# A change to a kernel

A Trainium2 kernel in raw Bass. Each change is traced through the code before it is run; then its result is given, and at the end why.

## The inputs

From the reference program:

~~~python
D_MODEL = 1024
BATCH = 1
SEQ = 512
DEPTH = 1
CHUNK = 64
Q_BLOCK = 128
EPS = 1e-6
NEG_INF = -1e30
N_ATTN_HEADS = 8
HEAD_DIM = D_MODEL // (2 * N_ATTN_HEADS)
V_HEAD_DIM = 2 * HEAD_DIM
QK_WIDTH = N_ATTN_HEADS * 2 * HEAD_DIM
ATTN_WIDTH = N_ATTN_HEADS * V_HEAD_DIM
D_RNN = (5 * D_MODEL) // 4
RNN_BLOCK = 64
N_RNN_BLOCKS = D_RNN // RNN_BLOCK
CONV_WIDTH = 4
RG_C = 8.0
N_BRANCH = 2
IN_SPLITS = (QK_WIDTH, 2 * QK_WIDTH, 2 * QK_WIDTH + ATTN_WIDTH,
             2 * QK_WIDTH + ATTN_WIDTH + D_RNN, 2 * QK_WIDTH + ATTN_WIDTH + 2 * D_RNN)
IN_COLS = 2 * QK_WIDTH + ATTN_WIDTH + 2 * D_RNN + N_BRANCH * D_MODEL
PEER_HEADS = 8
PEER_N_KEYS = 128
PEER_N_EXPERTS = PEER_N_KEYS ** 2
PEER_QDIM = 256
PEER_HALF = PEER_QDIM // 2
PEER_TOPK = 16
PEER_BLOCK = 128
MEM_LEN = 256
HEAD_DIM_2 = 64
ATTN_WIDTH_2 = D_MODEL // 2
N_Q_HEADS = ATTN_WIDTH_2 // HEAD_DIM_2
N_KV_HEADS = N_Q_HEADS // 4
Q_PER_KV = N_Q_HEADS // N_KV_HEADS
WINDOW = 128
BLOCK = 128
def setup_inputs(seed=0):
    out = dict(first_inputs(seed))
    for name, value in second_inputs(seed + 1).items():
        if name != "x":
            out[name + "_2"] = value
    return out
def setup_inputs(seed=0):
    import zlib
    import numpy as np
    out = dict(_drawn_inputs(seed))
    spreads = {}
    factors = {'b_gate': 4.836,
     'q_norm_g': 3.118,
     'k_norm_g': 2.879,
     'lambda_k2': 5.692,
     'subln_g': 2.781,
     'b_rg_a': 8.0,
     'b_rg_x': 8.0,
     'g_ffn1_2': 2.948,
     'g_mix_2': 3.229,
     'g_q_2': 8.0,
     'g_k_2': 8.0,
     'sinks_2': 200.0,
     'b_dw_2': 17.972,
     'g_conv_ln_2': 17.658,
     'b_conv_ln_2': 44.163,
     'g_mem_2': 8.0,
     'g_mq_2': 8.0,
     'g_mk_2': 8.0,
     'g_ffn2_2': 3.291}
    for name, (base, spread) in spreads.items():
        noise = np.random.default_rng([zlib.crc32(name.encode()), seed]).standard_normal(out[name].shape)
        drawn = base * np.exp(spread * noise) if base else spread * noise
        out[name] = jnp.asarray(drawn.astype(out[name].dtype))
    for name, factor in factors.items():
        out[name] = (out[name] * factor).astype(out[name].dtype)
    return out
~~~

## The kernel

This version passes the check below. Parts that the changes do not touch are left out, as marked.

~~~python
from contextlib import ExitStack
import concourse.bass as bass
from concourse import mybir
F32 = mybir.dt.float32
F32R = mybir.dt.float32r
BF16 = mybir.dt.bfloat16
U32 = mybir.dt.uint32
I32 = mybir.dt.int32
ALU = mybir.AluOpType
ACT = mybir.ActivationFunctionType
AX_X = mybir.AxisListType.X
T = 512
# ... lines 13 to 30 left out
NP = _cols()
# ... lines 32 to 55 left out
    for step in peer_order():
# ... lines 57 to 63 left out
        for half in range(2):
# ... lines 65 to 79 left out
    def __init__(self, sem, step=1):
        self.sem, self.step, self.n, self.at = sem, step, 0, {}
    def up(self, *names):
        self.n += self.step
        for name in names:
            self.at[name] = self.n
        return self.sem
class Blank:
    def then_inc(self, sem, n):
        return self
# ... lines 90 to 95 left out
class Waits:
    def __init__(self, eng, units):
        self.eng, self.seen, self.units, self.j = eng, {}, units, 0
    def wait_ge(self, signal, name):
        counting = not self.eng
        v = name if isinstance(name, int) else signal.at.get(name, 0) if counting else signal.at[name]
        if v > self.seen.get(id(signal), 0) and not counting:
            self.seen[id(signal)] = v
            self.eng.wait_ge(signal.sem, v)
    def unit(self, name, i):
        j = self.j
        assert self.units[j][:2] == (name, i), (self.units[j], name, i)
        self.j += 1
        return j
def f(ap):
    return ap.bitcast(F32)
def attention_order():
    out, ready, past, o_wait = [], {}, {"scores": -1, "values": -1}, []
    def proj():
        for h in range(8):
            out.append(("q0", h))
            yield
            out.append(("q1", h))
            while past["scores"] < h - 2:
                yield
            out.append(("qraw", h))
            yield
            out.append(("k0", h))
            yield
            out.append(("k1", h))
            yield
            ors = tuple(o_wait)
            o_wait.clear()
            out.append(("v0", h))
            yield
            out.append(("v1", h, ors))
            ready[h] = 1
            yield
            while past["values"] < h - 2:
                yield
            out.append(("vraw", h, ors))
            yield
            out.append(("rows", h))
            ready[h] = 2
            yield
# ... lines 141 to 147 stand in the diff
        if 1 <= n <= 32:
            out.append(("weigh", n - 1))
        next(side, None)
        if n < 32:
            while ready.get(n // 4, 0) < 1:
                next(side)
            out.append(("scores", n))
# ... lines 155 to 160 stand in the diff
                next(side)
            out.append(("values", n - 2))
            if (n - 2) % 4 == 3:
                past["values"] = h
# ... lines 165 to 171 stand in the diff
    def u(n):
        nonlocal s
        for _ in range(min(n, 1024 - s)):
            out.append(("u", s))
            s += 1
# ... lines 177 to 180 left out
    for n, step in enumerate((("top", 0, 0), ("top", 0, 1), ("cand", 0), ("best", 0), ("pick", 0, 0), ("pick", 0, 1), ("share", 0))):
        out.append(step + ((0, 2),))
        u((4, 4, 8, 8, 4, 4, 8)[n])
    for h in range(8):
        bs = (0 if h else 2, 4)
        for c in range(2):
            if h < 7:
                out.append(("pq", h + 1, c))
# ... lines 189 to 205 stand in the diff
        out.append(("rows", q))
    for q in range(16):
        if q + 3 < 16:
            out.append(("rows", q + 3))
# ... lines 210 to 220 left out
def mixer_unit(step, late=False):
    what, at = step[0], 1 if late else 0
    if what in ("v2", "u0", "ug0"):
        return "w_in2", {"v2": 5, "u0": 6, "ug0": 8}[what], 1024
    if what == "proj" and step[2] == at:
# ... lines 226 to 229 left out
    if what == "early" and step[2] == at:
        return "w_out2", step[1], 1024
    return None
def mixer_order():
    out, queries, mem, projected, held, rows = [], {0}, set(), set(), set(), set()
    bank = {("q", 0): (1, None), ("qs", 0): (1, ("q", 0)), ("qt", 0): (1, ("qs", 0))}
    before = {0: "kt", 1: ("qt", 0), 4: "ug0"}
    past, turn = {"scores": -1, "taps": 0}, [0]
    def take(x):
# ... lines 239 to 244 left out
        bank[x] = (b, before[b])
        before[b] = x
# ... lines 247 to 249 left out
    def fill():
        for x in (("q", 1), "u1", "ug1", ("q", 2), 0, ("q", 3), 1, ("q", 4), 2, ("q", 5), 3):
# ... lines 252 to 257 left out
            while not take(x):
                yield
            for p in range(3):
                out.append(("proj", x, p))
# ... lines 262 to 271 left out
        while 3 not in rows or 5 not in queries:
            yield
        for m in range(3):
            while m == 2 and "cs2" not in bank or not take(("o2", m)):
                yield
            for p in range(2):
                out.append(("early", m, p))
                yield
        while ("cparts",) not in out:
            yield
# ... lines 282 to 287 stand in the diff
                yield
# ... lines 289 to 294 stand in the diff
            done(("qs", i))
            yield
            out.append(("qscale", i))
            yield
            if i < 4:
                while not take(("qt", i)):
# ... lines 301 to 305 left out
                yield
# ... lines 307 to 313 stand in the diff
                done(("ms", c))
                yield
                while not take(("mr", c)):
# ... lines 317 to 323 left out
        while past["taps"] < 3 or ("cj", 29) not in out:
# ... lines 325 to 327 left out
        while not take("cs1"):
# ... lines 329 to 334 left out
        while not take("cs2"):
# ... lines 336 to 345 left out
    taps = iter([("c0",)] + [("cj", j) for j in range(30)])
    def tap():
        step = next(taps, None)
# ... lines 349 to 354 stand in the diff
    for n in range(26):
        if n < 24:
            i = n // 4
            while i not in queries or (i > 3 and i - 4 not in mem):
# ... lines 359 to 371 left out
        for row in late:
            out.append(("low", row))
            rows.add(row)
# ... lines 375 to 382 left out
    for step in taps:
# ... lines 384 to 386 left out
    for g in (side, beside):
        for _ in g:
            pass
    return out, bank
def build(nc, a, out):
    with ExitStack() as ctx:
        signals = []
        def signal(name, step=1):
            signals.append(Signal(ctx.enter_context(nc.semaphore(name)), step))
            return signals[-1]
# ... lines 397 to 404 left out
        NRAW, NW = 5, 5
        raw_t, _ = at("raw", NRAW * 1024, F32)
        whl_t, _ = at("whl", NW * 2048, F32R)
        X_t, _ = at("X", 4096, F32)
        H_t, h_off = at("H", 8192, F32R)
        GA_t, _ = at("GA", 8192, F32, offset=h_off)
        S_t, s_off = at("S", 16384, F32R)
        ST_t, _ = at("ST", 16384, F32, offset=s_off)
        scr_t, scr_off = at("scr", 10 * 512, F32)
        scr_r, _ = at("scr_r", 10 * 512, F32R, offset=scr_off)
        pad_t, pad_off = at("pad", 2 * 544, F32)
        pad_r, _ = at("pad_r", 2 * 544, F32R, offset=pad_off)
        place_t, _ = at("place", 512, I32, offset=pad_off)
        cst_t, _ = at("cst", NC_, F32)
        prm_t, _ = at("prm", NP, F32)
        cos_t, _ = at("rope", 1024, F32)
        idb_t, _ = at("idb", 128, BF16, size=2)
        m2b_t, _ = at("m2b", 256, BF16, size=2)
        m1b_t, _ = at("m1b", 64, BF16, size=2)
        sm_t, _ = at("sm", 256, F32)
        su_t, _ = at("su", 256, U32)
        assert pos[0] <= nc.sbuf_usable_end
        pb = ctx.enter_context(nc.psum_tensor("pb", [128, 4096], F32))
        bank = [pb[:, 512 * i:512 * i + 512] for i in range(8)]
# ... lines 429 to 435 left out
        ident, ones, blk, iota = cst(C_ID, 128), cst(C_ONE, 128), cst(C_BLK, 128), cst(C_IOTA, 128)
        perm, invf, eps, eps2, hpi = cst(C_PERM, 128), cst(C_INVF, 1), cst(C_EPS, 1), cst(C_EPS2, 1), cst(C_HPI, 1)
        def cut(ap, n, w=512):
            return [ap[:, w * k:w * k + w] for k in range(n)]
        X = cut(X_t, 8)
# ... lines 441 to 443 left out
        ST = ST_t[:, :]
        units = unit_order()
        unit_at = {u[:2]: j for j, u in enumerate(units)}
# ... lines 447 to 456 left out
        prod, act, dve, pool = signal("pe_products"), signal("act_results"), signal("dve_results"), signal("pool_results")
        w_hi, w_lo = signal("weight_high_parts"), signal("weight_low_parts")
        w_in = [signal(f"weights_landed{i}", 16) for i in range(NRAW)]
        x_in = [signal(f"x_landed{i}", 16) for i in range(4)]
        cst_in, prm_in, lam_in = signal("constants_landed", 16), signal("parameters_landed", 16), signal("lambdas_landed", 16)
        pos_in, mem_in = signal("positions_landed", 16), [signal(f"memory_landed{i}", 16) for i in range(4)]
        gate_out = [signal(f"gate_stored{i}", 16) for i in range(3)]
        gate_in = [signal(f"gate_landed{i}", 16) for i in range(4)]
# ... lines 465 to 471 stand in the diff
        ga_in = [signal(f"acts_and_weights_landed{i}", 16) for i in range(4)]
        x_out = signal("result_stored", 16)
# ... lines 474 to 480 left out
        oh, ol, ohf, olf = cut(S_t, 8), cut(S_t[:, 4096:8192], 8), cut(ST_t, 8), cut(ST_t[:, 4096:8192], 8)
# ... lines 482 to 488 left out
        gh, gl, first_q = oh, ol, (sum_sq, one_sq)
        o_root = [scr[8]] * 7 + [scr[7]]
# ... lines 491 to 528 left out
        yh, yl, yhf, ylf = cut(S_t, 8), cut(S_t[:, 4096:8192], 8), cut(ST_t, 8), cut(ST_t[:, 4096:8192], 8)
# ... lines 530 to 569 left out
        def tensor(eng, e):
# ... lines 571 to 575 left out
            def linear(j, o, hh, hl, ready, done, ks=range(8), kk=8, n=T, start=True, stop=True):
                q.wait_ge(w_lo, j + 1)
                for k in ks:
                    q.wait_ge(dve, ready[k])
                    c = slice(128 * k, 128 * k + 128)
                    last = triple(o[:, 0:n], whi(j)[:, c], wlo(j)[:, c], hh[k], hl[k],
                                  start and k == 0, stop and k == kk - 1)
                if k == kk - 1:
                    last.then_inc(prod.up(("w", j), done), 1)
# ... lines 585 to 595 left out
            def sum_of(tag):
                q.wait_ge(pool, ("sq", tag))
                e.matmul(bank[7], ones, sum_sq, start=True, stop=True, skip_group_check=True).then_inc(
# ... lines 599 to 629 left out
            def recurrence():
# ... lines 631 to 661 left out
                begun = [q.unit("w_brr", 2 * m + 1) for m in range(3)]
# ... lines 663 to 670 left out
            def first_attention():
                for step in attention:
# ... lines 673 to 679 left out
                    elif what == "k0":
                        if h:
                            q.wait_ge(act, ("gate_raw", h - 1))
# ... lines 683 to 686 left out
                    elif what == "k1":
                        q.wait_ge(act, ("q_sq", h))
                        e.matmul(bank[0], blk, qkf[h % 2][0], start=True, stop=True, skip_group_check=True).then_inc(
                            prod.up(("qs", h)), 1)
                        linear(jk, bank[1], Hh, Hl, h1, ("k", h), range(4, 8))
                    elif what == "v0":
# ... lines 693 to 696 left out
                        e.matmul(bank[1], blk, qkf[h % 2][2], start=True, stop=True, skip_group_check=True).then_inc(
                            prod.up(("ks", h)), 1)
                        linear(jv, bank[0], Hh, Hl, h1, None, range(2, 5))
                    elif what == "v1":
                        before = ("k_ln", h)
                        for o in step[2]:
                            q.wait_ge(act, before)
                            q.wait_ge(act, ("o_sq", o))
                            e.matmul(bank[1], ones, ohf[o], start=True, stop=True, skip_group_check=True).then_inc(
                                prod.up(("os", o)), 1)
                            before = ("o_ln", o)
                        linear(jv, bank[0], Hh, Hl, h1, ("v", h), range(5, 8))
                    elif what == "rows":
# ... lines 710 to 713 left out
                        last.then_inc(prod.up(("rows", h)), 1)
                    elif what == "g0":
                        q.wait_ge(act, ("k_ln", h))
                        q.wait_ge(act, before)
                        jg = q.unit("w_in", 44 + h)
                        linear(jg, bank[1], Hh, Hl, h1, None, range(4))
                    elif what == "g1":
                        linear(jg, bank[1], Hh, Hl, h1, ("gate", h), range(4, 8))
                    elif what == "scores":
# ... lines 723 to 725 left out
                        if n > 1:
                            q.wait_ge(act, ("exp", n - 2))
# ... lines 728 to 733 left out
                        for x, y, start in ((q_h, k_h, True), (q_h, k_l, False), (q_l, k_h, False)):
                            for c, b in enumerate(b2):
                                r = slice(64 * c, 64 * c + 64)
                                e.matmul(b[:, 0:keys], x[r, t], y[r, 0:keys], start=start, stop=False, skip_group_check=True)
                        for b in b2:
                            last = e.matmul(b[:, keys - 64:keys], idb_t[:, :], m1b_t[:, :], start=False, stop=True,
                                            skip_group_check=True)
# ... lines 741 to 752 left out
                    elif what == "values":
# ... lines 754 to 756 left out
                        if qb == 0:
                            q.wait_ge(act, ("o_sq", h - 1) if h else ("x_sig", 9))
                        for k in range(qb + 1):
                            c = slice(128 * k, 128 * k + 128)
                            last = triple(obank[:, 128 * qb:128 * qb + 128], vv[h % 2][0][:, c], vv[h % 2][1][:, c],
# ... lines 762 to 781 stand in the diff
                    elif m == 1:
                        q.wait_ge(act, before_out)
                    else:
                        q.wait_ge(dve, ("x", "1", m - 2))
                    linear(q.unit("w_out", m), bank[m % 2], mh, ml, [("merged", k) for k in range(8)], ("out", m))
            before_out = ("o_ln", 7)
            def experts():
                q.wait_ge(act, ("o_sq", 7))
                h2 = [("h", "2", k) for k in range(8)]
                ju = None
                for step in choice:
                    what = step[0]
                    if what == "u":
# ... lines 795 to 801 left out
                        linear(ju, bank[i % 2], Hh, Hl, h2, ("u", i), (k,))
                    elif what == "pq":
                        h, c = step[1:]
                        n = 2 * h + c
# ... lines 806 to 812 stand in the diff
                            q.wait_ge(dve, ("pq", n - 2))
                            linear(j, bank[pq_bank[c]], Hh, Hl, h2, ("pq", n))
                    elif what == "sk":
# ... lines 816 to 820 left out
                        q.wait_ge(dve, ("top", n - 2) if n > 1 else ("bra", 7))
# ... lines 822 to 833 left out
                    elif what == "g":
# ... lines 835 to 839 left out
                        last = e.matmul(bank[gbank[n % 4]][:, c], hot2[n % 4][:, c], hot1[n % 4][:, c], start=True, stop=True,
                                        skip_group_check=True)
                        if k % 4 == 3:
                            last.then_inc(prod.up(("g", n)), 1)
                for g in range(16):
                    w = wac[g % 2]
                    for half in range(2):
                        for p in range(4):
                            j = q.unit("pv", (2 * g + half) * 4 + p)
                            q.wait_ge(w_lo, j + 1)
                            q.wait_ge(dve, ("wact", g, p))
                            for i in range(2):
                                for d in range(4):
                                    m = 4 * half + d
# ... lines 854 to 863 left out
                                    if (g, p, i) == (15, 3, 1):
                                        q.wait_ge(dve, ("tail", 63))
# ... lines 866 to 906 left out
            def mixer():
# ... lines 908 to 919 left out
                def empty(x):
                    b, before = mixbank[x]
                    if before:
                        q.wait_ge(*mixed_out(before))
                    return bank[b]
                jx = {}
                for step in mixing:
# ... lines 927 to 930 left out
                    elif what == "u0":
                        q.wait_ge(act, ("mk_sq", 1))
                        linear(q.unit("w_in2", 6), bank[3], Hh, Hl, hx, ("u2", 0))
                    elif what == "ug0":
                        q.wait_ge(act, ("mv_raw", 0))
                        linear(q.unit("w_in2", 8), bank[4], Hh, Hl, hx, ("ug2", 0))
                    elif what == "kroot":
                        q.wait_ge(act, "k2_sq")
                        e.matmul(bank[0], blk, khf, start=True, stop=True, skip_group_check=True).then_inc(prod.up("ks2"), 1)
                    elif what == "kturn":
                        q.wait_ge(act, "k2_ln")
                        q.wait_ge(dve, "k2_scaled")
                        e.matmul(bank[0], perm, klf, start=True, stop=True, skip_group_check=True).then_inc(
# ... lines 944 to 950 left out
                    elif what == "proj":
# ... lines 952 to 956 left out
                        linear(jx[x], bank[mixbank[x][0]], Hh, Hl, hx, done, (range(3), range(3, 6), range(6, 8))[p])
# ... lines 958 to 971 left out
                    elif what == "early":
                        m, p = step[1:]
                        if p == 0:
# ... lines 975 to 981 stand in the diff
                        q.wait_ge(act, ("mq_sq", i))
                        e.matmul(b, blk, qdf[i % 2][0], start=True, stop=True, skip_group_check=True).then_inc(
                            prod.up(("mqs", i)), 1)
                    elif what == "qturn":
                        i = step[1]
                        b = empty(("qt", i))
                        q.wait_ge(dve, ("mq_scaled", i))
                        e.matmul(b, perm, qdf[i % 2][1], start=True, stop=True, skip_group_check=True).then_inc(
                            prod.up(("mqt", i)), 1)
                    elif what == "mroot":
# ... lines 992 to 994 left out
                        e.matmul(b[:, 0:256], blk, mkhf[c], start=True, stop=True, skip_group_check=True).then_inc(
# ... lines 996 to 1004 left out
                    elif what == "csum1":
                        b = empty("cs1")
                        q.wait_ge(dve, ("cv", 29))
                        e.matmul(b, ones, ylf[4], start=True, stop=False, skip_group_check=True)
                        q.wait_ge(act, "c_raw")
                        e.matmul(b, ones, ylf[5], start=False, stop=True, skip_group_check=True).then_inc(
                            prod.up("csum1"), 1)
                    elif what == "csum2":
                        b = empty("cs2")
                        q.wait_ge(act, ("c_sq", 1))
                        e.matmul(b, ones, yhf[4], start=True, stop=False, skip_group_check=True)
                        e.matmul(b, ones, yhf[5], start=False, stop=True, skip_group_check=True).then_inc(
                            prod.up("csum2"), 1)
                    elif what == "scores":
                        n = step[1]
                        i, qb = n // 4, n % 4
                        first, _, key = mix_from(n)
# ... lines 1022 to 1032 left out
                        for x, y in ((0, k_h), (0, k_l), (1, k_h)):
                            for c in range(2):
                                r = slice(64 * c, 64 * c + 64)
                                last = e.matmul(both[:, c, first:256], qd[i % 2][x][r, t], y[r, k], start=x == 0 and y is k_h,
                                                stop=x == 1 and i > 3, skip_group_check=True)
                        for c in range(2) if i < 4 else ():
                            last = e.matmul(both[:, c, first:256], idb_t[:, :], m2b_t[:, first:256], start=False, stop=True,
                                            skip_group_check=True)
# ... lines 1041 to 1050 left out
                    elif what == "values":
                        n = step[1]
                        first, _, key = mix_from(n)
# ... lines 1054 to 1065 left out
                for m in range(8):
                    b, before = out_bank[m]
# ... lines 1068 to 1074 stand in the diff
            experts()
            ffn("3")
            mixer()
            ffn("5")
        def scalar(eng, e):
# ... lines 1080 to 1090 left out
            def copy(o, x):
                return e.activation(o, x, ACT.Copy)
            def split(upto):
                while hi_done[0] < min(upto, len(units)):
# ... lines 1095 to 1101 left out
            def root(name, src, r, width, sum_of, gain=1.0, bias=None):
                ln, rs = name
                q.wait_ge(prod, sum_of)
                run(ACT.Ln, r, src, scale=gain / width, bias=eps if bias is None else bias).then_inc(act.up(ln), 1)
                q.wait_ge(act, act.n)
                run(ACT.Exp, r, r, scale=-0.5).then_inc(act.up(rs), 1)
# ... lines 1108 to 1110 left out
            def norm(tag, sq, r, b, hi, mid=lambda: None, free=()):
                mid()
                root((("ln", tag), ("rstd", tag)), b, r, D, ("sums", tag))
# ... lines 1114 to 1205 left out
                        weights("w_brr", 2 * m)
                    weights("w_brr", 2 * m + 1)
# ... lines 1208 to 1214 stand in the diff
                        q.wait_ge(prod, ("q", h))
# ... lines 1216 to 1218 left out
                    elif what == "k1":
                        q.wait_ge(dve, ("q", h - 1) if h else ("m", 7))
                        root((("q_ln", h), ("q_r", h)), bank[0], scr[6], 64, ("qs", h))
# ... lines 1222 to 1224 left out
                    elif what == "v0":
# ... lines 1226 to 1229 left out
                        root((("k_ln", h), ("k_r", h)), bank[1], scr[7], 64, ("ks", h))
                        q.wait_ge(dve, ("k_scaled", h))
                        copy(qk[i][2], qkf[i][3]).then_inc(act.up(("k_hi", h)), 1)
                    elif what == "v1":
                        for o in step[2]:
                            q.wait_ge(dve, ("o", o - 1) if o else 0)
                            root((("o_ln", o), ("o_r", o)), bank[1], o_root[o], 128, ("os", o), 1.0 / 0.64, eps2)
                    elif what == "vraw":
# ... lines 1238 to 1241 left out
                        for o in step[2]:
                            q.wait_ge(dve, ("o_scaled", o))
                            copy(oh[o], olf[o]).then_inc(act.up(("o_hi", o)), 1)
                    elif what == "rows":
                        q.wait_ge(prod, ("rows", h))
                        copy(vv[i][0], bank[0]).then_inc(act.up(("v_hi", h)), 1)
                    elif what == "g1":
# ... lines 1249 to 1251 left out
                        copy(scr[9], bank[1]).then_inc(act.up(("gate_raw", h)), 1)
                    elif what == "scores":
# ... lines 1254 to 1264 left out
                        last.then_inc(act.up(("exp", n)), 1)
# ... lines 1266 to 1272 left out
                    elif what == "values" and step[1] % 4 == 3:
                        h = step[1] // 4
                        q.wait_ge(prod, ("values", step[1]))
# ... lines 1276 to 1287 stand in the diff
                    q.wait_ge(gate_in[m % 4], ("gate", 8 + m))
                    run(ACT.Sigmoid, s, s, bias=prm("b_gate", m)).then_inc(act.up(("agate", m)), 1)
                    weights("w_bra", m)
# ... lines 1291 to 1298 left out
            def experts():
                norm("2", scr, scr[8], bank[7], Hh, lambda: split(unit_at["w_pq", 0] + NW - 1))
# ... lines 1301 to 1392 left out
            def mixer():
# ... lines 1394 to 1407 left out
                for step in mixing:
                    what = step[0]
                    unit = mixer_unit(step)
                    if unit and step[:2] == ("early", 2):
# ... lines 1412 to 1418 left out
                    elif what == "kroot":
                        root(("k2_ln", "k2_r"), bank[0], scr[7], 64, "ks2")
# ... lines 1421 to 1442 left out
                    elif what == "qraw":
# ... lines 1444 to 1448 left out
                        copy(qdf[i % 2][1], b)
# ... lines 1450 to 1456 stand in the diff
                        q.wait_ge(dve, ("mq_turned", i) if i < 4 else ("mq_scaled", i))
# ... lines 1458 to 1464 stand in the diff
                        q.wait_ge(prod, ("mr", c))
                        copy(mvh[c], bank[mixbank["mr", c][0]][:, 0:256]).then_inc(act.up(("mv_hi", c)), 1)
                        q.wait_ge(dve, ("mk_scaled", c))
# ... lines 1468 to 1475 left out
                    elif what == "csum2":
                        root(("c_ln", "c_r"), bank[mixbank["cs2"][0]], scr[6], 256, "csum2")
                    elif what == "cscale":
# ... lines 1479 to 1481 left out
                        for c in range(2):
                            q.wait_ge(act, ("c_silu", c))
                            copy(yh[4 + c], ylf[4 + c]).then_inc(act.up(("y_hi", 4 + c)), 1)
                    elif what == "soft":
                        n = step[1]
                        first, end, _ = mix_from(n)
# ... lines 1488 to 1502 left out
                    elif what == "mixed":
# ... lines 1504 to 1508 left out
                        if n % 4 == 3:
                            q.wait_ge(act, ("mixed", n))
                            copy(yh[row], ylf[row]).then_inc(act.up(("y_hi", row)), 1)
# ... lines 1512 to 1523 left out
        def vector(eng, e):
            q, lo_done = Waits(eng, units), [0]
            def then(inst, *names):
                inst.then_inc(dve.up(*names), 1)
                q.wait_ge(dve, dve.n)
            def tt(o, x, y, op):
                return e.tensor_tensor(o, x, y, op)
# ... lines 1531 to 1670 left out
            def scaled_o(heads):
                for o in heads:
                    q.wait_ge(act, ("o_r", o))
                    stt(olf[o], olf[o], prm("subln_g"), o_root[o], ALU.mult, ALU.mult).then_inc(dve.up(("o_scaled", o)), 1)
                    q.wait_ge(act, ("o_hi", o))
                    tt(ol[o], olf[o], f(oh[o]), ALU.subtract).then_inc(dve.up(("o", o)), 1)
# ... lines 1677 to 1683 left out
                    then(stt(mx, mx, 0.125, sink, ALU.mult, ALU.max))
                    ts(nm, mx, -1.0, ALU.mult).then_inc(dve.up(("mmax", n)), 1)
# ... lines 1686 to 1692 stand in the diff
                        q.wait_ge(act, ("q_r", h))
                        stt(qkf[i][1], qkf[i][1], prm("q_norm_g"), scr[6], ALU.mult, ALU.mult).then_inc(dve.up(("q_scaled", h)), 1)
# ... lines 1695 to 1701 left out
                    elif what == "vraw":
                        scaled_o(step[2])
                    elif what == "rows":
# ... lines 1705 to 1710 left out
                    elif what == "weigh":
# ... lines 1712 to 1715 left out
                        q.wait_ge(act, ("exp", n))
# ... lines 1717 to 1720 left out
                    elif what == "turn":
                        n = step[1]
                        keys = 128 * (n % 4 + 1)
                        q.wait_ge(act, ("turn_hi", n))
# ... lines 1725 to 1738 stand in the diff
                for m in range(8):
                    weights("w_out", m)
# ... lines 1741 to 1757 left out
            def experts():
                norm("2", X, gains("norm2_g"), scr, scr[8], Hh, Hl)
                q.wait_ge(prod, ("out", 7))
                for step in choice:
# ... lines 1762 to 1842 left out
                    elif what == "rows":
                        n = step[1]
                        if n == 4:
                            q.wait_ge(tail_in, "lists")
# ... lines 1847 to 1857 left out
                for g in range(16):
                    for half in range(2):
                        for p in range(4):
                            weights("pv", (2 * g + half) * 4 + p)
                            if half == 0 and g < 15:
# ... lines 1863 to 1869 stand in the diff
                            tt(X[m][:, t], X[m][:, t], bank[m][:, t], ALU.add).then_inc(dve.up(("pv", g, m)), 1)
                            if g == 15 and m > 4:
                                gained("3", m - 1, "g_ffn1_2", Hh, Hl, ("h", "3", m - 1))
# ... lines 1873 to 1879 stand in the diff
                    q.wait_ge(row_in[j % 4], ("row", j))
                    if j == 0:
                        ts(tail_sum, tail_row[0], w, ALU.mult).then_inc(dve.up(("tail", 0)), 1)
                    else:
                        q.wait_ge(dve, ("tail", j - 1))
                        stt(tail_sum, tail_row[j % 4], w, tail_sum, ALU.mult, ALU.add).then_inc(dve.up(("tail", j)), 1)
# ... lines 1886 to 1896 left out
            def ffn(tag):
                f_ = "1" if tag == "3" else "2"
                beside = before_mixer() if tag == "3" else iter(())
                for gi in range(4):
# ... lines 1901 to 1914 left out
                    if gi:
                        for m in range(8):
# ... lines 1917 to 1920 left out
                            if gi > 1:
                                next(beside, None)
# ... lines 1923 to 1941 left out
            def mixer():
# ... lines 1943 to 1951 left out
                for step in mixing:
# ... lines 1953 to 2027 left out
                    elif what == "cparts":
                        for c in range(2):
                            q.wait_ge(act, ("y_hi", 4 + c))
                            tt(yl[4 + c], ylf[4 + c], f(yh[4 + c]), ALU.subtract).then_inc(dve.up(("y", 4 + c)), 1)
                    elif what == "soft":
                        n = step[1]
                        first, end, _ = mix_from(n)
# ... lines 2035 to 2057 left out
                    elif what == "low":
                        row = step[1] if step[1] < 4 else step[1] + 2
                        q.wait_ge(act, ("y_hi", row))
                        tt(yl[row], ylf[row], f(yh[row]), ALU.subtract).then_inc(dve.up(("y", row)), 1)
                for m in range(8):
                    if m > 2:
                        weights("w_out2", m)
                    q.wait_ge(prod, ("out2", m))
# ... lines 2066 to 2070 left out
            def by_position(x, s, b, turned, sin_done, done, before=None):
                q.wait_ge(prod, turned)
                if before:
                    q.wait_ge(dve, before)
# ... lines 2075 to 2085 left out
        def gpsimd(eng, e):
# ... lines 2087 to 2116 left out
            q.wait_ge(tail_in, "lists")
            q.wait_ge(dve, "experts")
# ... lines 2119 to 2127 stand in the diff
                    q.wait_ge(dve, ("tail", j - 4))
                e.indirect_dma_start(tail_row[j % 4], None, a["pv_rows"],
# ... lines 2130 to 2137 left out
        def sync(eng, e):
            q, loaded = Waits(eng, units), [0]
            def load(upto):
                while loaded[0] < min(upto, len(units)):
# ... lines 2142 to 2195 left out
            def first_attention():
                for step in attention:
# ... lines 2198 to 2202 left out
                    elif what == "g1":
                        q.wait_ge(act, ("gate_raw", h))
# ... lines 2205 to 2319 left out
        def _(eng):
            sync(eng, eng)
        @block.scalar
        def _(eng):
            scalar(eng, eng)
        @block.vector
        def _(eng):
            vector(eng, eng)
        @block.gpsimd
        def _(eng):
            gpsimd(eng, eng)
        @block.tensor
        def _(eng):
# ... lines 2333 to 2362 left out
    d["w_bra"] = tiles(z["w_br_attn"][0])
# ... lines 2364 to 2437 left out
~~~

## The check

Each version is built for the chip and then run in the instruction-level simulator with its race detector on. The run must end, and the outputs must be finite and agree with the reference within bounds. A version can fail by a data race, a semaphore race, a deadlock, NaN or inf, wrong values, a read of memory that it has not written, or a refusal by the build. The simulator fills memory that was never written with NaN and refuses most reads of bytes that still belong to an earlier tile. The race detector takes semaphore waits and drains, with what follows from them, as order. Queue order serves between TensorE's matmuls and transposes, except in the row-tile case below; on another engine it does not order a compute instruction's write after an earlier compute instruction's read, whatever the distance. It also counts as data races, when nothing orders them, two engines on one PSUM bank and 32-partition quadrant, reads included; two matmuls from different row tiles of one tiling mode into one bank and quadrant; and two Pool instructions in which different Q7 cores both read or both write the same 16 partitions, the cores being counted from each operand's start partition. A wait on an engine's compute instruction covers its earlier compute instructions. Most reads of SBUF or PSUM bytes last written under another tensor's name are refused, padding included.

## Change 1, to the kernel above

~~~diff
--- before.py
+++ after.py
@@ -141,7 +141,14 @@
             out.append(("g0", h))
             yield
             out.append(("g1", h))
-    side = proj()
+        while 6 not in o_wait:
+            yield
+        yield
+        out.append(("last", 6))
+    side, begun = proj(), iter([(m, ks) for m in range(3) for ks in ((0, 3), (3, 6))] + [(m, (6, 7)) for m in range(3)])
+    def begin(n):
+        for _ in range(n):
+            out.append(("begin",) + next(begun))
     for n in range(34):
         if n >= 2:
             out.append(("turn", n - 2))
@@ -155,6 +162,8 @@
             if n % 4 == 3:
                 past["scores"] = n // 4
         next(side, None)
+        if n > 30:
+            begin(n - 30 if n < 33 else 1)
         if n >= 2:
             h = (n - 2) // 4
             while ready[h] < 2:
@@ -165,7 +174,9 @@
                 o_wait.append(h)
     for _ in side:
         pass
-    out.append(("last", tuple(o_wait)))
+    begin(2)
+    out.append(("last", 7))
+    begin(3)
     return out
 def peer_order():
     out, s = [], 0
@@ -189,17 +200,17 @@
             out.append(("top", h, c, bs))
             if h < 7:
                 out.append(("lo", h + 1, c))
-            u(8 + 8 * c)
+            u(8 + 8 * c if h else 8)
         for c, step in enumerate(("cand", "best")):
             out.append((step, h, bs))
             if h < 7:
                 out.append(("sk", h + 1, c))
-            u(8)
+            u(8 if h else 8 * c)
         for c in range(2):
             out.append(("pick", h, c, bs))
-            u(8)
+            u(8 if h else 8 * c)
         out.append(("share", h, bs))
-        u(8)
+        u(24 if h == 7 else 8 if h else 0)
     out.append(("over",))
     u(8)
     for q in range(3):
@@ -282,6 +293,11 @@
         for m in range(3):
             out.append(("early", m, 2))
             yield
+        while 4 not in rows:
+            yield
+        for m in range(3):
+            out.append(("early", m, 3))
+            yield
     def chain():
         for i in range(1, 6):
             while ("q", i) not in projected or past["scores"] < i - 2:
@@ -289,6 +305,8 @@
             out.append(("qraw", i))
             done(("q", i))
             yield
+            if i in (2, 3):
+                yield
             while not take(("qs", i)):
                 yield
             out.append(("qroot", i))
@@ -307,7 +325,7 @@
             out.append(("qparts", i))
             queries.add(i)
             yield
-            for c in range(2) if i == 1 else ():
+            for c in (i - 2,) if i in (2, 3) else ():
                 while not take(("ms", c)):
                     yield
                 out.append(("mroot", c))
@@ -349,6 +367,7 @@
         if step:
             out.append(step)
     side, beside, late = fill(), chain(), []
+    next(side)
     def more():
         next(side, None)
         next(beside, None)
@@ -465,7 +484,7 @@
         spilled = [signal(f"acts_stored{i}", 16) for i in range(3)]
         zeroed = signal("table_of_weights_cleared", 16)
         put_in = [signal(f"shares_added{i}", 16) for i in range(3)]
-        tail_in, picked = signal("last_tokens_lists_landed", 16), signal("last_tokens_acts_landed", 16)
+        tail_in, picked = signal("last_tokens_lists_landed", 16), [signal(f"last_tokens_acts_landed{i}", 16) for i in range(2)]
         row_in = [signal(f"rows_of_second_table_landed{i}", 16) for i in range(4)]
         gd_in = [signal(f"first_weights_landed{i}", 16) for i in range(4)]
         g_out = [signal(f"shares_stored{i}", 16) for i in range(2)]
@@ -762,20 +781,22 @@
                                           dts[n % 2][0][:, c], dts[n % 2][1][:, c], k == 0, k == qb)
                         last.then_inc(prod.up(("values", n)), 1)
                     elif what == "last":
-                        before = ("gate_raw", 7)
-                        for o in step[1]:
-                            q.wait_ge(act, before)
-                            q.wait_ge(act, ("o_sq", o))
-                            e.matmul(bank[1], ones, ohf[o], start=True, stop=True, skip_group_check=True).then_inc(
-                                prod.up(("os", o)), 1)
-                            before = ("o_ln", o)
+                        q.wait_ge(act, ("gate_raw", 7) if h == 6 else ("o_ln", 6))
+                        q.wait_ge(act, ("o_sq", h))
+                        e.matmul(bank[1], ones, ohf[h], start=True, stop=True, skip_group_check=True).then_inc(
+                            prod.up(("os", h)), 1)
+                    elif what == "begin":
+                        m, ks = step[1:]
+                        if ks[0] == 0:
+                            q.unit("w_bra", m)
+                            q.wait_ge(act, ("exp", 30) if m < 2 else ("exp", 31))
+                        linear(unit_at["w_bra", m], bank[2 + m], oh, ol, [("o", k) for k in range(8)], None, range(*ks))
             def merge():
                 for m in range(8):
-                    if m < 2:
-                        q.wait_ge(act, ("exp", 30))
-                    else:
-                        q.wait_ge(dve, ("bra", m - 2))
-                    linear(q.unit("w_bra", m), bank[2 + m % 2], oh, ol, [("o", h) for h in range(8)], ("bra", m))
+                    if m > 2:
+                        q.wait_ge(dve, ("bra", m - 3))
+                    linear(q.unit("w_bra", m) if m > 2 else unit_at["w_bra", m], bank[2 + m % 3], oh, ol,
+                           [("o", h) for h in range(8)], ("bra", m), range(8) if m > 2 else range(7, 8))
                 for m in range(8):
                     if m == 0:
                         q.wait_ge(dve, ("v", 7))
@@ -806,7 +827,7 @@
                         j = q.unit("w_pq", n)
                         if n == 0:
                             q.unit("w_pq", 1)
-                            q.wait_ge(dve, ("bra", 6))
+                            q.wait_ge(dve, ("bra", 7))
                             q.wait_ge(dve, ("turned", 31))
                             two(j, (bank[pq_bank[0]], bank[pq_bank[1]]), gh, gl, [("g", "2", k) for k in range(8)], (("pq", 0), ("pq", 1)), "2")
                         else:
@@ -975,7 +996,7 @@
                             jx["out", m] = q.unit("w_out2", m)
                             empty(("o2", m))
                         linear(jx["out", m], bank[mixbank["o2", m][0]], yh, yl, [("y", k) for k in range(8)], None,
-                               range(2 * p, 2 * p + 2))
+                               range(2 * p, 2 * p + 2 - p // 3))
                     elif what == "qroot":
                         i = step[1]
                         b = empty(("qs", i))
@@ -1068,7 +1089,7 @@
                     if before:
                         q.wait_ge(*before)
                     j = jx["out", m] if m < 3 else q.unit("w_out2", m)
-                    linear(j, bank[b], yh, yl, [("y", k) for k in range(8)], ("out2", m), range(6, 8) if m < 3 else range(8))
+                    linear(j, bank[b], yh, yl, [("y", k) for k in range(8)], ("out2", m), range(7, 8) if m < 3 else range(8))
             recurrence()
             first_attention()
             merge()
@@ -1208,7 +1229,7 @@
             def first_attention():
                 for step in attention:
                     what, h = step[0], step[1]
-                    i = h % 2 if what != "last" else 0
+                    i = h % 2
                     if what in ("q0", "k0", "v0", "g0"):
                         weights("w_in", {"q0": 0, "k0": 8, "v0": 16, "g0": 44}[what] + h)
                     if what == "qraw":
@@ -1276,12 +1297,10 @@
                         copy(olf[h], obank)
                         run(ACT.Square, ohf[h], obank).then_inc(act.up(("o_sq", h)), 1)
                     elif what == "last":
-                        for o in step[1]:
-                            q.wait_ge(dve, ("o", 5))
-                            root((("o_ln", o), ("o_r", o)), bank[1], o_root[o], 128, ("os", o), 1.0 / 0.64, eps2)
-                        for o in step[1]:
-                            q.wait_ge(dve, ("o_scaled", o))
-                            copy(oh[o], olf[o]).then_inc(act.up(("o_hi", o)), 1)
+                        q.wait_ge(dve, ("o", 5))
+                        root((("o_ln", h), ("o_r", h)), bank[1], o_root[h], 128, ("os", h), 1.0 / 0.64, eps2)
+                        q.wait_ge(dve, ("o_scaled", h))
+                        copy(oh[h], olf[h]).then_inc(act.up(("o_hi", h)), 1)
             def merge():
                 for m in range(8):
                     s = scr[m % 4]
@@ -1450,7 +1469,7 @@
                         run(ACT.Square, qdf[i % 2][0], b).then_inc(act.up(("mq_sq", i)), 1)
                     elif what == "qroot":
                         i = step[1]
-                        q.wait_ge(dve, ("mk_scaled", 1) if i == 2 else ("mq_scaled", i - 1) if i else ("h", "4", 7))
+                        q.wait_ge(dve, ("mk_scaled", i - 3) if i in (3, 4) else ("mq_scaled", i - 1) if i else ("h", "4", 7))
                         root((("mq_ln", i), ("mq_r", i)), bank[mixbank["qs", i][0]], scr[8], 64, ("mqs", i))
                     elif what == "qparts":
                         i = step[1]
@@ -1458,7 +1477,7 @@
                         copy(qd[i % 2][0], qdf[i % 2][1]).then_inc(act.up(("mq_hi", i)), 1)
                     elif what == "mroot":
                         c = step[1]
-                        q.wait_ge(dve, ("mk_scaled", 0) if c else ("mq_scaled", 1))
+                        q.wait_ge(dve, ("mq_scaled", 2 + c))
                         root((("mk_ln", c), ("mk_r", c)), bank[mixbank["ms", c][0]][:, 0:256], scr[8][:, 0:256], 64, ("ms", c))
                     elif what == "mparts":
                         c = step[1]
@@ -1686,7 +1705,7 @@
             def first_attention():
                 for step in attention:
                     what, h = step[0], step[1]
-                    i = h % 2 if what != "last" else 0
+                    i = h % 2
                     if what in ("q0", "k0", "v0", "g0"):
                         weights("w_in", {"q0": 0, "k0": 8, "v0": 16, "g0": 44}[what] + h)
                     if what == "k1":
@@ -1725,14 +1744,14 @@
                         tt(dts[n % 2][1][:, 0:keys], tbank[:, 0:keys], f(dts[n % 2][0][:, 0:keys]), ALU.subtract).then_inc(
                             dve.up(("turned", n)), 1)
                     elif what == "last":
-                        scaled_o(step[1])
+                        scaled_o((h,))
             def merge():
                 for m in range(8):
                     s = scr[m % 4]
                     weights("w_bra", m)
                     q.wait_ge(act, ("agate", m))
                     q.wait_ge(prod, ("bra", m))
-                    then(tt(s, bank[2 + m % 2], s, ALU.mult), ("bra", m))
+                    then(tt(s, bank[2 + m % 3], s, ALU.mult), ("bra", m))
                     tt(s, s, X[m], ALU.add).then_inc(dve.up(("sum", m)), 1)
                     q.wait_ge(act, ("merged_hi", m))
                     tt(ml[m], s, f(mh[m]), ALU.subtract).then_inc(dve.up(("merged", m)), 1)
@@ -1863,7 +1882,7 @@
                                 acts(g + 1, (p,))
                             elif half and g == 15:
                                 gained("3", p, "g_ffn1_2", Hh, Hl, ("h", "3", p))
-                            tail(8 * g + 4 * half + p - 32)
+                            tail(8 * g + 4 * half + p - 40)
                         for d in range(4):
                             m, t = 4 * half + d, slice(0, TD if g < 15 else T)
                             q.wait_ge(prod, ("pv", g, m))
@@ -1873,7 +1892,8 @@
                 gained("3", 7, "g_ffn1_2", Hh, Hl, ("h", "3", 7))
             def tail(j):
                 if j == -1:
-                    q.wait_ge(picked, ("pick", 63))
+                    q.wait_ge(picked[0], ("pick", 62))
+                    q.wait_ge(picked[1], ("pick", 63))
                     then(tt(tail_w, share_t, act_t, ALU.mult))
                 elif 0 <= j < 64:
                     w = tail_w[:, j:j + 1]
@@ -2119,9 +2139,11 @@
             for i in range(3):
                 q.wait_ge(spilled[(125 + i) % 3], ("act", 125 + i))
             for j in range(64):
+                if j > 1:
+                    q.wait_ge(picked[j % 2], ("pick", j - 2))
                 e.indirect_dma_start(act_t[:, j:j + 1], None, a_rows,
                                      bass.IndirectOffsetOnAxis(ap=picks[:, j:j + 1], axis=0)).then_inc(
-                    picked.up(("pick", j)), 16)
+                    picked[j % 2].up(("pick", j)), 16)
             q.wait_ge(prod, "over")
             for j in range(64):
                 if j > 3:
~~~

### Trace

1. Hunks in order.
- attention_order: proj now ends with a wait for 6 in o_wait, one more yield, then ("last", 6). New begin steps start w_bra for m = 0..2 in banks 2, 3, 4. ("last", 7) comes after the loop.
- peer_order: the u counts move from head 0 to head 7.
- mixer_order: early part 3 is added, an extra yield for i in 2, 3, mroot is split over i = 2, 3, and next(side) runs once early.
- picked becomes two semaphores.
- Tensor: last, begin, merge over bank[2 + m % 3], the pq wait, the early range, the final out2 range.
- Scalar: i, last, qroot and mroot waits.
- Vector: i, last, merge bank, tail offset 32 to 40, picked waits.
- Pool: waits on picked before each later gather.

2. picked. Before, one semaphore took 64 gathers in flight and was awaited only at its total. Now gather j increments picked[j % 2], after `if j > 1: q.wait_ge(picked[j % 2], ("pick", j - 2))`. j = 2 waits picked[0] >= 16, j = 3 waits picked[1] >= 16, and j = 63 waits picked[1] >= 31*16 = 496. Each semaphore has one DMA in flight at a time, so 16 means that one DMA landed, as the Trainium skill's DMA page asks. Vector waits picked[0] at pick 62 and picked[1] at pick 63, both 512. Since pick 62 follows 60 and so on, all 64 columns are covered. Closed.

3. tail offset. Calls are tail(8g + 4half + p - 40), for g, half, p up to 15, 1, 3: the last is 120 + 4 + 3 - 40 = 87, and -1 occurs at 39 (g = 4, half = 1, p = 3). j = 63 occurs at 103 (g = 12, half = 1, p = 3). Tensor waits ("tail", 63) at (15, 3, 1), which is later. Does Pool's row gather j wait on tail j - 4 in a cycle? Pool waits "over" and then the rows; Vector's tail j needs only row j. At g = 4 the picks do not depend on Vector's later work. No cycle.

4. u counts in peer_order. Head 0 before: top 8 + 16, cand/best 8 + 8, pick 8 + 8, share 8, a total of 64. After: top c = 0 and 1 give 8 each, 16; cand/best `u(8 if h else 8 * c)` gives 0 + 8; pick gives 0 + 8; share gives 0. Total 32. Head 7 share gives 24 against 8, so +16. The sum before was 56 in the prologue + 8*64 = 568, then 8 after over, and the rest in hidden lines. After: 56 + 32 + 6*64 + 80 = 552. u is clamped by 1024 - s; the total falls by 16, and whether the loops at the end still reach 1024 depends on hidden lines 210 to 220. Tensor's u order is by s, so indices stay consecutive. The u units are loaded in unit_order, which lines 32 to 79 build by iterating `for step in peer_order()`; the unit order follows the new sequence by construction.

5. Would a shortage of 16 u matter? The q loop has 16 rounds. The passing total up to over is 568 + 8 = 576, leaving 448 for the tail; after, 464. 448 = 16*28, 464 = 16*29. The loop body is unseen, so completion of the last 16 cannot be read here. A natural close is a remainder call to u, or a surplus with the min clamp. It stays open, with no printed evidence of a shortage.

6. attention: when is 6 in o_wait? values n - 2 with (n - 2) % 4 == 3 appends h; h = 6 is n - 2 = 27, n = 29. side must then get to the final while before n = 29. The generator's ("g1", 7) precedes it. o_wait is cleared only in proj's v0 steps, up to h = 7, so by then 0..5 should be consumed; scalar's `q.wait_ge(dve, ("o", 5))` assumes so in the old code too, where "last" held (6, 7). `for _ in side: pass` at the end runs after n = 33, when 6 is present, so the loop ends. The next after n = 29 is at n = 30, which leaves the while and yields (or yields once more), and n = 31 appends ("last", 6) if one next per turn serves. At n = 30: next(side) sees 6, passes the while and reaches the second yield. At n = 31: append ("last", 6), before begin(1).

7. Begin calls: n = 31 gives begin(1): (0, (0, 3)). n = 32 gives begin(2): (0, (3, 6)), (1, (0, 3)). n = 33 gives begin(1): (1, (3, 6)). After: begin(2): (2, (0, 3)), (2, (3, 6)). Then last 7, then begin(3): (m, (6, 7)) for each m. Total 1 + 2 + 1 + 2 + 3 = 9, matching 6 + 3 items.

8. Bank use. scores banks: the wait `q.wait_ge(act, ("exp", n - 2))` shows two alternating pairs, and the old merge wrote banks 2 and 3 after exp 30. So the even pair is 2, 3 and the odd pair 4, 5. Begin for m = 0, 1 waits exp 30, and m = 2 (bank 4) waits exp 31. At list time n = 31 the order is weigh 30, scores 31 (bank pair 4, 5), last 6, begin (0), turn and values. exp 30 is made by Scalar at ("scores", 30), listed at n = 30. Does Vector read banks 2, 3 for row maxima? Scalar's exp follows that max. Old merge relied on the same wait for both banks, while the odd pair's last is 31, also read by its exp. Closed, if turn's tbank is not in 2..4; tbank comes from other banks, since turn (n - 2) runs concurrently with scores n in the passing code and for its banks scores n waits only exp n - 2. obank and tbank would collide with scores otherwise.

9. Deadlock on Tensor order. begin (0, (0, 3)) at n = 31 waits dve ("o", k) for k = 0..2: given long before. (3, 6) at n = 32 waits o 5, produced in vraw 7. It also waits w_lo for units w_bra 0 to 2. Scalar and Vector call `weights("w_bra", m)` for these in merge, listed after first_attention. Scalar's `split(upto)` runs ahead: weights(name, i) splits up to some units later; NW = 5 slots. Is the lookahead enough? Tensor blocks on w_lo(j + 1) for w_bra 0 at n = 31, and Scalar's steps must reach it without needing Tensor's later steps. The last weights call before is ("g0", 7), w_in 51. After it w_bra 0, 1, 2 are the next units if unit_order puts them there. A lookahead of NW - 1 = 4, the unit itself counted, is suggested by `split(unit_at["w_pq", 0] + NW - 1)`, which splits up to three units past. Three units beyond w_in 51 fit five slots. The units before w_bra in the attention order are the gate and v units of head 7, and the unit assertion in q.unit uses a running index; begin m = 0 at n = 31, m = 1 at n = 32, m = 2 after, sequential after g0 7. Closed as far as printed.

10. linear in begin: done is None and kk = 8, so `if k == kk - 1` with k at most 6 leaves no increment. start at k = 0, stop at k = 7. range(7, 8) in merge uses ready ("o", 7) and increments ("w", j), ("bra", m). Banks 2, 3, 4 hold one open group each; the begin order interleaves different banks only, so first_mm clears none of another's bits. merge m = 3 waits bra 0, writes bank 2; m = 7 writes bank 3 after bra 4. bra reads bank[2 + m % 3]: same mapping.

11. last: Tensor for h = 6 waits gate_raw 7, o_sq 6 and writes bank 1; h = 7 waits o_ln 6. o_root[6] = scr[8], o_root[7] = scr[7]. o 6 (scr[8] read) follows o_scaled 6. Scalar's ("last", 6) at n = 31 waits ("o", 5) and o_scaled 6. Vector's `scaled_o((6,))` waits o_r 6, then o_hi 6: no cycle. scr[7]'s earlier reader is k_scaled, before o. Scalar writes scr[8] after o 5. The old code did the same. before_out is ("o_ln", 7), unchanged.

12. pq now waits bra 7, which covers banks 2..4 with bra 5, 6, 7 (4, 2, 3 for m = 5, 6, 7 gives m = 5: 4; 6: 2; 7: 3). sk already waits bra 7. Bank 4 is last read by bra 5, covered by 7.

13. mixer. early p = 3: range(6, 8 - 1) = range(6, 7), waits y 6; row 4 maps to y index 6 in low. Gate `while 4 not in rows`. Final is range(7, 8). p = 0..2: p // 3 = 0. The mixer_unit hooks use step[2] == at only, 0 or 1. Bank counts in `take` cover o2. Old ranges 0..6 then 6..8, new ranges 0..7 then 7..8: complete.

14. scr[8] chain: qroot 2 waits mq_scaled 1, mroot 0 (after qparts 2) waits mq_scaled 2, qroot 3 waits mk_scaled 0, mroot 1 (after qparts 3) waits mq_scaled 3, qroot 4 waits mk_scaled 1, qroot 5 waits mq_scaled 4. Each overwrite follows the last reader. mk_scaled 1 comes by chain order before qroot 4. The scores loop waits `i > 3 and i - 4 not in mem`, so mem 0 is needed for i = 4 and mem 1 for i = 5, and chain makes both by i = 3. Does chain stall at past["scores"] < i - 2? i = 3 needs scores 1, available. Closed. qd[i % 2] and the q turn slots keep their waits.

15. next(side) once before the loop appends only the first fill steps, with bank state from the initial dict: q 1 takes a bank whose predecessor is recorded by take. Its proj waits that predecessor through empty(x). Scalar and Vector follow mixing in the same order.

16. Weighing: no printed line leaves an access unordered. The riskiest new access is the w_bra partial sum in bank 4 while scores 31 ran there; `q.wait_ge(act, ("exp", 30) if m < 2 else ("exp", 31))` closes it. The open residues are the weight lookahead at n = 31 and the u remainder, both in lines left out. The forecast is a pass, with a hang as the main alternative.

Verdict before the run: it passes the check (chance of passing: 71 in 100).

### Result

The version passed the check.

## Why change 1 passed

A near version failed with a semaphore race:

~~~text
SemaphoreRace: Pool (I-11847) waits for semaphore $138 last_tokens_acts_landed >= 16, which can be met by Pool (I-11841) (incremented it to 16) and also by Pool (I-11844) (incremented it to 32): on hardware the wait may pass after either.
~~~

From that version to this one:

~~~diff
--- before.py
+++ after.py
@@ -485,5 +485,5 @@
         zeroed = signal("table_of_weights_cleared", 16)
         put_in = [signal(f"shares_added{i}", 16) for i in range(3)]
-        tail_in, picked = signal("last_tokens_lists_landed", 16), signal("last_tokens_acts_landed", 16)
+        tail_in, picked = signal("last_tokens_lists_landed", 16), [signal(f"last_tokens_acts_landed{i}", 16) for i in range(2)]
         row_in = [signal(f"rows_of_second_table_landed{i}", 16) for i in range(4)]
         gd_in = [signal(f"first_weights_landed{i}", 16) for i in range(4)]
@@ -1893,5 +1893,6 @@
             def tail(j):
                 if j == -1:
-                    q.wait_ge(picked, ("pick", 63))
+                    q.wait_ge(picked[0], ("pick", 62))
+                    q.wait_ge(picked[1], ("pick", 63))
                     then(tt(tail_w, share_t, act_t, ALU.mult))
                 elif 0 <= j < 64:
@@ -2140,8 +2141,8 @@
             for j in range(64):
                 if j > 1:
-                    q.wait_ge(picked, ("pick", j - 2))
+                    q.wait_ge(picked[j % 2], ("pick", j - 2))
                 e.indirect_dma_start(act_t[:, j:j + 1], None, a_rows,
                                      bass.IndirectOffsetOnAxis(ap=picks[:, j:j + 1], axis=0)).then_inc(
-                    picked.up(("pick", j)), 16)
+                    picked[j % 2].up(("pick", j)), 16)
             q.wait_ge(prod, "over")
             for j in range(64):
~~~

The fault lay in the throttle on the 64 gathers into `act_t`. The earlier kernel put them all on one semaphore, but its only wait was for the total, 64 × 16 = 1024, which only all 64 gathers together can reach. Change 1 adds a wait before gather `j` on gather `j - 2`.

The near version kept one semaphore. At j = 2 it waited for 16 while gathers 0 and 1 were both in flight. The message says the `last_tokens_acts_landed` wait for 16 "can be met by" I-11841 "and also by" I-11844; these are gathers 0 and 1, since `up` gives `("pick", 0)` the count 16 and `("pick", 1)` the count 32.

The passing version uses `picked[j % 2]` for both increment and wait. Gather 2 waits for 16 on the even semaphore, which only gather 0 has raised. Gather 3 does the same on the odd one with gather 1, and gather 63 waits for 31 × 16 = 496. Two gathers stay in flight, one per semaphore. Vector waits for both final values, 32 × 16 = 512 each.

The deciding rule is the message's: a wait may not be met by an increment that it did not count, unless that increment is ordered after the wait or after the increments that the wait counted. Nothing orders gather 1's increment after gather 0's or after the wait. The Trainium skill's DMA page gives the chip's reason: when DMAs in flight share a semaphore, one's early completions can fill another's count, so it asks for one semaphore per in-flight slot.

The trace in hindsight. The forecast was right. Step 2 decided it: one gather in flight per semaphore, with 496 and 512 recounted correctly.

Step 6 is false where it says "n = 31 appends ("last", 6)". The loop calls `next(side, None)` twice per turn, so at n = 30 the first call appends ("g1", 7), passes the `while` and yields, and the second appends the step, after scores 30. Nor does `side` reach the `while` before n = 29, as the step asks: it gets there in that first call at n = 30. Step 11's "at n = 31" and step 8's list for n = 31 repeat this. The slip is harmless: the step still precedes every begin. Step 8's list also puts turn after begin, but ("turn", 29) is the first step listed at n = 31. Step 11 names `o` 6 as the read of scr[8]; the printed reader is `o_scaled` 6.

Steps 5, 8, 9, 13 and 15 leaned on left-out lines: the u remainder, the score and turn banks, the weight lookahead and the bank table. The pass settles those doubts for the simulator. Step 16 called bank 4 the riskiest access, but the near run points to `picked`.

To carry over. When a change adds intermediate waits to a stream of DMAs that had only been awaited at its total, list which can be in flight at each wait and check that none that the wait does not count raises its semaphore, unless ordered after those that it counts.
